# A change to a kernel

A Trainium2 kernel in Tile. Each change is traced through the code before it is run; then its result is given, and at the end why.

## The reference

~~~python
import jax, jax.numpy as jnp
from jax import lax
import numpy as np
D_MODEL = 1024
BATCH = 1
SEQ = 2048
DEPTH = 1
RET_HEADS = 8
RET_HEAD_DIM = 64
RET_WIDTH = RET_HEADS * RET_HEAD_DIM
RET_CHUNK = 128
MLA_HEADS = 8
MLA_NOPE_DIM = 64
MLA_ROPE_DIM = 32
MLA_V_DIM = 64
MLA_Q_RANK = 256
MLA_KV_RANK = 128
MLA_WIDTH = MLA_HEADS * MLA_V_DIM
MIX_WIDTH = RET_WIDTH + MLA_WIDTH
IN_WIDTH = 4 * RET_WIDTH + MLA_Q_RANK + MLA_KV_RANK + MLA_ROPE_DIM
D_FF = 2816
CONV_WIDTH = 3
Q_BLOCK = 128
ROPE_BASE = 10000.0
EPS = 1e-6
kernel_name = "hybrid_retention_mla_convffn"
def rms_norm(x, w):
    xf = x.astype(jnp.float32)
    y = xf * lax.rsqrt(jnp.mean(xf * xf, axis=-1, keepdims=True) + EPS)
    return (y * w.astype(jnp.float32)).astype(x.dtype)
def rope(x, positions):
    d = x.shape[-1]
    inv_freq = ROPE_BASE ** (-jnp.arange(0, d, 2, dtype=jnp.float32) / d)
    ang = positions.astype(jnp.float32)[..., None] * inv_freq
    if x.ndim == 4:
        ang = ang[:, :, None, :]
    cos, sin = jnp.cos(ang), jnp.sin(ang)
    xf = x.astype(jnp.float32)
    x1, x2 = xf[..., : d // 2], xf[..., d // 2:]
    return jnp.concatenate([x1 * cos - x2 * sin, x1 * sin + x2 * cos], axis=-1).astype(x.dtype)
def retention(q, k, v):
    B, S, H, dk = q.shape
    dv = v.shape[-1]
    C = RET_CHUNK
    N = S // C
    log_gamma = jnp.log1p(-jnp.power(2.0, -5.0 - jnp.arange(H, dtype=jnp.float32)))
    qc = q.astype(jnp.float32).reshape(B, N, C, H, dk)
    kc = k.astype(jnp.float32).reshape(B, N, C, H, dk)
    vc = v.astype(jnp.float32).reshape(B, N, C, H, dv)
    idx = jnp.arange(C, dtype=jnp.float32)
    diff = idx[:, None] - idx[None, :]
    decay_mask = jnp.where(diff >= 0, jnp.exp(log_gamma[:, None, None] * jnp.maximum(diff, 0.0)), 0.0)
    scores = jnp.einsum('bnihd,bnjhd->bnhij', qc, kc) * decay_mask
    o_inner = jnp.einsum('bnhij,bnjhe->bnihe', scores, vc)
    zeta = jnp.exp(log_gamma[:, None] * (C - 1.0 - idx))
    chunk_states = jnp.einsum('bnjhd,hj,bnjhe->nbhde', kc, zeta, vc)
    chunk_decay = jnp.exp(log_gamma * C)[None, :, None, None]
    def step(R, s_n):
        return chunk_decay * R + s_n, R
    _, r_prev = lax.scan(step, jnp.zeros((B, H, dk, dv), jnp.float32), chunk_states)
    r_prev = jnp.moveaxis(r_prev, 0, 1)
    xi = jnp.exp(log_gamma[:, None] * (idx + 1.0))
    o_cross = jnp.einsum('bnihd,bnhde,hi->bnihe', qc, r_prev, xi)
    return (o_inner + o_cross).reshape(B, S, H, dv)
def retention_group(q, k, v, g, positions, gn_w):
    B, S, _ = q.shape
    q = rope(q.reshape(B, S, RET_HEADS, RET_HEAD_DIM), positions)
    k = rope(k.reshape(B, S, RET_HEADS, RET_HEAD_DIM), positions) * (RET_HEAD_DIM ** -0.5)
    v = v.reshape(B, S, RET_HEADS, RET_HEAD_DIM)
    o = retention(q, k, v)
    mu = jnp.mean(o, axis=-1, keepdims=True)
    var = jnp.mean(jnp.square(o - mu), axis=-1, keepdims=True)
    o = ((o - mu) * lax.rsqrt(var + EPS)).reshape(B, S, RET_WIDTH) * gn_w.astype(jnp.float32)
    return (jax.nn.silu(g.astype(jnp.float32)) * o).astype(g.dtype)
def mla_group(c_q, c_kv, k_pe, positions, q_norm_w, w_uq, kv_norm_w, w_ukv):
    B, S, _ = c_q.shape
    H = MLA_HEADS
    q = jnp.einsum('bsr,rf->bsf', rms_norm(c_q, q_norm_w), w_uq).reshape(B, S, H, MLA_NOPE_DIM + MLA_ROPE_DIM)
    q_nope = q[..., :MLA_NOPE_DIM]
    q_pe = rope(q[..., MLA_NOPE_DIM:], positions)
    kv = jnp.einsum('bsr,rf->bsf', rms_norm(c_kv, kv_norm_w), w_ukv).reshape(B, S, H, MLA_NOPE_DIM + MLA_V_DIM)
    k_nope = kv[..., :MLA_NOPE_DIM]
    v = kv[..., MLA_NOPE_DIM:]
    k_pe = rope(k_pe, positions)
    scale = (MLA_NOPE_DIM + MLA_ROPE_DIM) ** -0.5
    N = S // Q_BLOCK
    qn_b = jnp.moveaxis(q_nope.reshape(B, N, Q_BLOCK, H, MLA_NOPE_DIM), 1, 0)
    qp_b = jnp.moveaxis(q_pe.reshape(B, N, Q_BLOCK, H, MLA_ROPE_DIM), 1, 0)
    key_pos = jnp.arange(S)
    neg = jnp.finfo(jnp.float32).min
    def block(args):
        qn, qp, blk = args
        s = (jnp.einsum('bqhd,bkhd->bhqk', qn, k_nope)
             + jnp.einsum('bqhr,bkr->bhqk', qp, k_pe)).astype(jnp.float32) * scale
        q_pos = blk * Q_BLOCK + jnp.arange(Q_BLOCK)
        s = jnp.where(key_pos[None, :] <= q_pos[:, None], s, neg)
        p = jax.nn.softmax(s, axis=-1).astype(v.dtype)
        return jnp.einsum('bhqk,bkhd->bqhd', p, v)
    o = lax.map(block, (qn_b, qp_b, jnp.arange(N)))
    return jnp.moveaxis(o, 0, 1).reshape(B, S, MLA_WIDTH)
def conv_ffn(h, w_up, conv_w, conv_b, w_down):
    S = h.shape[1]
    u = jnp.einsum('bsd,df->bsf', h, w_up)
    up = jnp.pad(u, ((0, 0), (CONV_WIDTH - 1, 0), (0, 0)))
    u = conv_b + sum(conv_w[j] * up[:, j:j + S] for j in range(CONV_WIDTH))
    gate, val = u[..., :D_FF], u[..., D_FF:]
    return jnp.einsum('bsf,fd->bsd', jax.nn.silu(gate) * val, w_down)
def setup_inputs(seed: int = 0) -> dict:
    key = jax.random.key(seed)
    ks = jax.random.split(key, 20)
    f32 = jnp.float32
    def nrm(k, shape, fan_in):
        return jax.random.normal(k, shape, f32) * (fan_in ** -0.5)
    def gain(k, shape):
        return 1.0 + 0.02 * jax.random.normal(k, shape, f32)
    x = jax.random.normal(ks[0], (BATCH, SEQ, D_MODEL), f32)
    offset = jax.random.randint(ks[1], (BATCH, 1), 0, 4096, dtype=jnp.int32)
    positions = (offset + jnp.arange(SEQ, dtype=jnp.int32)[None, :]).astype(jnp.int32)
    return {
        "x": x,
        "positions": positions,
        "attn_norm_w": gain(ks[2], (DEPTH, D_MODEL)),
        "w_in": nrm(ks[3], (DEPTH, D_MODEL, IN_WIDTH), D_MODEL),
        "ret_gn_w": gain(ks[4], (DEPTH, RET_WIDTH)),
        "mla_q_norm_w": gain(ks[5], (DEPTH, MLA_Q_RANK)),
        "w_uq": nrm(ks[6], (DEPTH, MLA_Q_RANK, MLA_HEADS * (MLA_NOPE_DIM + MLA_ROPE_DIM)), MLA_Q_RANK),
        "mla_kv_norm_w": gain(ks[7], (DEPTH, MLA_KV_RANK)),
        "w_ukv": nrm(ks[8], (DEPTH, MLA_KV_RANK, MLA_HEADS * (MLA_NOPE_DIM + MLA_V_DIM)), MLA_KV_RANK),
        "w_out": nrm(ks[9], (DEPTH, MIX_WIDTH, D_MODEL), MIX_WIDTH),
        "ffn_norm_w": gain(ks[10], (DEPTH, D_MODEL)),
        "w_up": nrm(ks[11], (DEPTH, D_MODEL, 2 * D_FF), D_MODEL),
        "conv_w": nrm(ks[12], (DEPTH, CONV_WIDTH, 2 * D_FF), CONV_WIDTH),
        "conv_b": 0.01 * jax.random.normal(ks[13], (DEPTH, 2 * D_FF), f32),
        "w_down": nrm(ks[14], (DEPTH, D_FF, D_MODEL), D_FF),
        "final_norm_w": gain(ks[15], (D_MODEL,)),
    }
def reference(x, positions, attn_norm_w, w_in, ret_gn_w, mla_q_norm_w, w_uq, mla_kv_norm_w, w_ukv,
              w_out, ffn_norm_w, w_up, conv_w, conv_b, w_down, final_norm_w):
    splits = np.cumsum([RET_WIDTH, RET_WIDTH, RET_WIDTH, RET_WIDTH, MLA_Q_RANK, MLA_KV_RANK]).tolist()
    for l in range(DEPTH):
        h = rms_norm(x, attn_norm_w[l])
        proj = jnp.einsum('bsd,df->bsf', h, w_in[l])
        r_q, r_k, r_v, r_g, c_q, c_kv, k_pe = jnp.split(proj, splits, axis=-1)
        y_ret = retention_group(r_q, r_k, r_v, r_g, positions, ret_gn_w[l])
        y_mla = mla_group(c_q, c_kv, k_pe, positions, mla_q_norm_w[l], w_uq[l],
                          mla_kv_norm_w[l], w_ukv[l])
        mixed = jnp.concatenate([y_ret, y_mla.astype(y_ret.dtype)], axis=-1)
        x = x + jnp.einsum('bsm,md->bsd', mixed, w_out[l])
        x = x + conv_ffn(rms_norm(x, ffn_norm_w[l]), w_up[l], conv_w[l], conv_b[l], w_down[l])
    return rms_norm(x, final_norm_w)
_drawn_inputs = setup_inputs
def setup_inputs(seed=0):
    import zlib
    import numpy as np
    out = dict(_drawn_inputs(seed))
    spreads = {}
    factors = {'attn_norm_w': 3.02,
     'ret_gn_w': 18.077,
     'mla_q_norm_w': 8.0,
     'mla_kv_norm_w': 8.0,
     'ffn_norm_w': 11.617,
     'conv_b': 22.642,
     'final_norm_w': 8.199}
    for name, (base, spread) in spreads.items():
        noise = np.random.default_rng([zlib.crc32(name.encode()), seed]).standard_normal(out[name].shape)
        drawn = base * np.exp(spread * noise) if base else spread * noise
        out[name] = __import__('jax').numpy.asarray(drawn.astype(out[name].dtype))
    for name, factor in factors.items():
        out[name] = (out[name] * factor).astype(out[name].dtype)
    return out
~~~

## The kernel

This version passes the check below. Parts that the changes do not touch are left out, as marked.

~~~python
import math
from contextlib import ExitStack
import numpy as np
import concourse.bacc as bacc
import concourse.bass as bass
import concourse.tile as tile
from concourse import mybir
from concourse.bass_utils import run_bass_kernel_spmd
F32 = mybir.dt.float32
F32R = mybir.dt.float32r
I32 = mybir.dt.int32
AF = mybir.ActivationFunctionType
# ... lines 13 to 15 left out
DRAM = bass.MemoryType.DRAM
P = 128
D = 1024
S = 2048
NT = S // P
KC = D // P
HALF = S // 2
TH = HALF // P
H = 8
DFF = 2816
NFB = DFF // P
# ... lines 27 to 42 left out
Z1_ORDER = (8, 12, 9, 13, 10, 14, 11, 15)
class Block:
    def __init__(self, ctx, tc, a):
        self.ctx, self.tc, self.nc, self.a = ctx, tc, tc.nc, a
    def split(self, hi, lo, src, hi_eng="act", lo_eng="pool"):
        nc = self.nc
        if hi_eng == "act":
            nc.scalar.activation(hi, src, AF.Copy)
        else:
            nc.vector.tensor_copy(hi, src)
        eng = nc.gpsimd if lo_eng == "pool" else nc.vector
        eng.tensor_tensor(lo, src, f32(hi), op=ALU.subtract)
# ... lines 55 to 59 left out
    def load_split(self, src, shape, w=None, lo_eng="pool", raw=None, prepare=None):
        n = math.prod(shape[1:])
        r = (self.raw.tile([P, D], F32, name="raw") if raw is None else raw)[:, :n]
        if w is None:
            w = self.ring.tile([P, 2, D], F32R, name="w")[:, :, :n]
# ... lines 65 to 70 left out
        self.split(w[:, 0], w[:, 1], r, "act", lo_eng)
        return w[:, 0], w[:, 1]
    def rstd(self, pool, ms, tag, mult=1.0, eps=None, more=None):
        nc = self.nc
        w = ms.shape[-1]
        m2 = 1.0 / (mult * mult)
        v = pool.tile([P, w], F32, name=f"v_{tag}")
        r = pool.tile([P, w], F32, name=f"r_{tag}")
        z = pool.tile([P, w], F32, name=f"z_{tag}")
        if more is not None:
            nc.vector.scalar_tensor_tensor(v, ms, EPS, more, op0=ALU.add, op1=ALU.add)
        elif eps is None:
            nc.vector.tensor_scalar(v, ms, m2, m2 * EPS, op0=ALU.mult, op1=ALU.add)
        else:
            nc.vector.scalar_tensor_tensor(v, ms, m2, eps, op0=ALU.mult, op1=ALU.add)
        nc.vector.tensor_scalar(r.bitcast(I32), v.bitcast(I32), -0.5, RSQRT_MAGIC, op0=ALU.mult, op1=ALU.add)
        nc.vector.tensor_tensor(z, r, r, op=ALU.mult)
        nc.vector.scalar_tensor_tensor(z, z, -0.375 * RSQRT_A, v, op0=ALU.mult, op1=ALU.mult)
        nc.vector.scalar_tensor_tensor(r, z, 0.375 * RSQRT_A * RSQRT_B, r, op0=ALU.add, op1=ALU.mult)
        nc.vector.tensor_tensor(z, r, r, op=ALU.mult)
        nc.vector.scalar_tensor_tensor(z, z, 64.0 / 9.0, v, op0=ALU.mult, op1=ALU.mult)
        nc.vector.scalar_tensor_tensor(z, z, -10.0 / 3.0, z, op0=ALU.add, op1=ALU.mult)
        nc.vector.scalar_tensor_tensor(r, z, 5.0, r, op0=ALU.add, op1=ALU.mult)
        return r
    def norm(self, xt, wb, dst=None):
        nc = self.nc
        sq = self.c1.tile([P, D], F32, name="hn")
        dst = sq if dst is None else dst
        ss = self.cs.tile([P, 1], F32, name="ss")
        nc.scalar.activation(sq, xt, AF.Square, scale=D ** -0.5, accum_out=ss)
        r = self.rstd(self.cs, ss, "n")
        nc.vector.scalar_tensor_tensor(dst, xt, r, wb, op0=ALU.mult, op1=ALU.mult)
        return dst
    def turn(self, hn, hi, lo, psum, pstag, half):
        nc = self.nc
        tp = psum.tile([P, 4, P], F32, name=pstag)
        for k in range(4):
            kc = 4 * half + k
            nc.tensor.transpose(tp[:, k, :], hn[:, kc * P:(kc + 1) * P], self.ident)
        sl = slice(4 * half, 4 * half + 4)
        self.split(hi[:, sl, :], lo[:, sl, :], tp, "act", "dve")
# ... lines 112 to 127 left out
    def rope_tables(self, t0, r):
# ... lines 129 to 131 left out
        nc.scalar.activation(self.sgnT[:, sl, 0:32], r[:, 0], AF.Sin, scale=-1.0)
# ... lines 133 to 148 left out
    def in_mm(self, out, h, W, part):
        wh, wl = W[part]
        for k in range(2):
            kc = 2 * part + k
            self.mm3(out, h[:, 0, kc, :], h[:, 1, kc, :], wh[:, k, :], wl[:, k, :], kc == 0, kc == KC - 1)
    def stage_1(self, early, late):
        nc, a, tc = self.nc, self.a, self.tc
        e1 = early.enter_context(tc.tile_pool(name="me1", bufs=1))
        e2 = early.enter_context(tc.tile_pool(name="me2", bufs=2))
        e3 = early.enter_context(tc.tile_pool(name="me3", bufs=3))
        c1 = late.enter_context(tc.tile_pool(name="m1", bufs=1, side="right"))
# ... lines 160 to 164 left out
        def load_x(pair):
            if 2 * pair < NT:
                x2 = self.ring.tile([P, 2, D], F32, name="w")
                nc.sync.dma_start(x2, a["x"][2 * pair * P:(2 * pair + 2) * P, :].rearrange("(t p) d -> p t d", p=P))
                xts[2 * pair], xts[2 * pair + 1] = x2[:, 0], x2[:, 1]
        def squares(tok, lt, ps):
            ss = e2.tile([P, 3], F32, name="ss")
            if tok < NT:
                hns[tok] = e2.tile([P, D], F32, name="hn")
                nc.scalar.activation(hns[tok], xts[tok], AF.Square, scale=D ** -0.5, accum_out=ss[:, 0:1])
            if ps is not None:
                lat = lats[lt] = e2.tile([P, 416], F32, name="lat")
                nc.scalar.activation(lat[:, 0:256], ps[:, 0:256], AF.Square, scale=256 ** -0.5, accum_out=ss[:, 1:2])
                nc.scalar.activation(lat[:, 256:384], ps[:, 256:384], AF.Square, scale=128 ** -0.5, accum_out=ss[:, 2:3])
            sl = slice(0 if tok < NT else 1, 1 if ps is None else 3)
            r = self.rstd(e2, ss[:, sl], f"n{sl.stop - sl.start}")
            if tok < NT:
                if 2 <= tok < 6:
                    hn, xt, c = hns[tok], xts.pop(tok), D // 2
                    nc.scalar.activation(hn[:, c:], xt[:, c:], AF.Copy, scale=r[:, 0:1])
                    nc.vector.scalar_tensor_tensor(hn[:, :c], xt[:, :c], r[:, 0:1], wb[:, :c], op0=ALU.mult, op1=ALU.mult)
                    nc.gpsimd.tensor_tensor(hn[:, c:], hn[:, c:], wb[:, c:], op=ALU.mult)
                else:
                    nc.vector.scalar_tensor_tensor(hns[tok], xts.pop(tok), r[:, 0:1], wb, op0=ALU.mult, op1=ALU.mult)
                if tok % 2:
                    load_x(tok // 2 + 2)
            return ps is not None and r[:, 1 - sl.start:3 - sl.start]
        def turned(tok, half):
            if tok < NT:
                if half == 0:
                    hts[tok] = e3.tile([P, 2, KC, P], F32R, name="hT")
                h = hts[tok]
                self.turn(hns[tok], h[:, 0], h[:, 1], ps_t, "tp", half)
                if half:
                    hns.pop(tok)
                    nc.sync.dma_start(f32(self.hT_s[tok]), f32(h))
        def latent(tok, ps, r):
# ... lines 202 to 207 left out
            cs = self.cosT[:, tok, 0:32:2].unsqueeze(1).broadcast_to([P, 2, 16])
            sn = self.sgnT[:, tok, 0:64:2].rearrange("p (two d) -> p two d", two=2)
            nc.vector.tensor_tensor(k1, kr, cs, op=ALU.mult)
            nc.vector.tensor_tensor(k2, kr[:, ::-1, :], sn, op=ALU.mult)
            nc.vector.tensor_tensor(lat[:, 384:416], k1.rearrange("p a b -> p (a b)"), k2.rearrange("p a b -> p (a b)"), op=ALU.add)
        def latent_turned(tok, cT, kp):
            i = tok % 4
            lat = lats.pop(tok)
# ... lines 216 to 220 left out
            self.split(cT[:, 0, :, sl], cT[:, 1, :, sl], tp[:, 0:3, :], "act", "dve")
# ... lines 222 to 233 left out
        def q_rows(j, g, cT):
            ps = ps_m.tile([P, 512], F32, name="pm")
            cs = slice(j * P, (j + 1) * P)
            for r in range(2):
                self.mm3(ps, wn[0][:, r, cs], wn[1][:, r, cs], cT[:, 0, r, :], cT[:, 1, r, :], r == 0, r == 1)
            rows_out(ps, [self.q_s[2 * j + b, g, 0:64] for b in range(2)], 64)
        us, later, flip = {}, [], [False]
        def q_rot(j, sw, g, cT, tf):
# ... lines 242 to 245 left out
            cs = slice(sw * 256 + j * P, sw * 256 + (j + 1) * P)
            for r in range(2):
                self.mm3(ps, wpe[0][:, r, cs], wpe[1][:, r, cs], cT[:, 0, r, :], cT[:, 1, r, :], r == 0, r == 1)
# ... lines 249 to 252 left out
        def k_rows(j, g, cT):
            ps = ps_m.tile([P, 512], F32, name="pm")
            cs = slice(j * P, (j + 1) * P)
            self.mm3(ps, wkv[0][:, 0, cs], wkv[1][:, 0, cs], cT[:, 0, 2, :], cT[:, 1, 2, :], True, True)
# ... lines 257 to 263 left out
        def unit():
            late = later[:]
            later.clear()
            if owed:
                f, args = owed.pop(0)
# ... lines 269 to 277 left out
        x2 = self.ring.tile([P, 2, D], F32, name="w")
# ... lines 279 to 282 left out
        wb = e1.tile([P, D], F32, name="anw")
        nc.sync.dma_start(wb, a["attn_norm_w"].broadcast_to([P, D]))
        squares(0, None, None)
        spare = self.ring.tile([P, 2, D], F32, name="w")
# ... lines 287 to 298 left out
        def turn_one():
            t, grp, rot = rots.pop(0)
# ... lines 301 to 304 left out
        for tok in range(NT):
# ... lines 306 to 318 left out
            for part in range(4):
# ... lines 320 to 340 left out
                if tok == 1:
# ... lines 342 to 345 left out
                    if part == 2:
                        wkv = self.load_split(a["w_ukv"], [P, 2, 512], c1.tile([P, 2, D], F32R, name="wkv"))
            hts.pop(tok)
# ... lines 349 to 353 left out
        latent(NT - 1, ps, squares(NT, NT - 1, ps))
        while owed or later:
            unit()
        rots.append((NT - 1, group, self.rope_fm(NT - 1, tf, e2, ps_t)))
# ... lines 358 to 378 left out
    def att_pools(self, ctx):
# ... lines 380 to 390 left out
        r = self.raw.tile([P, D], F32, name="raw")[:, :640]
# ... lines 392 to 400 left out
    def side_by_side(self, first, second, share):
        done = [0.0, 0.0]
        for cost in first:
            done[0] += cost
            while second is not None and done[1] < done[0] * share:
                step = next(second, None)
                if step is None:
# ... lines 408 to 422 left out
    def out_weights(self, kcs):
        for kc in kcs:
            wh, wl = self.load_split(self.a["w_out"][kc * P:(kc + 1) * P, :], [P, D], lo_eng="pool" if kc % 2 else "dve")
            self.Wo[kc] = [(wh[:, dh * 512:(dh + 1) * 512], wl[:, dh * 512:(dh + 1) * 512]) for dh in range(2)]
    def out_weights_att(self, kc):
        r = self.u2.rearrange("p a b -> p (a b)")
        self.nc.sync.dma_start(r, self.a["w_out"][kc * P:(kc + 1) * P, :])
        self.Wo[kc] = []
        for w, dh in zip(self.slots(1), range(2)):
            self.split(w[:, 0:512], w[:, 512:], r[:, dh * 512:(dh + 1) * 512])
            self.Wo[kc].append((w[:, 0:512], w[:, 512:]))
    def next_weights(self, p):
        self.Wr.pop(p)
# ... lines 436 to 440 left out
    def ret_stream(self):
# ... lines 442 to 450 left out
        for p in (0, 2):
            load(0)
            for ch in range(8):
                load(ch)
                for j in range(2):
# ... lines 456 to 459 left out
                    for _ in range(8):
                        yield next(it)
                        if pend is not None:
# ... lines 463 to 465 left out
                    if pend is not None:
# ... lines 467 to 469 left out
                hs.pop(ch)
# ... lines 471 to 496 left out
    def ret_chunk(self, p, ch, W, hs):
# ... lines 498 to 503 left out
        for tt in range(2):
# ... lines 505 to 513 left out
            cs = self.cosT[:, tok, :].unsqueeze(1).unsqueeze(1).broadcast_to([P, 4, 2, 32])
            sn = self.sgnT[:, tok, :].rearrange("p (two d) -> p two d", two=2).unsqueeze(1).broadcast_to([P, 4, 2, 32])
            nc.scalar.activation(vg[:, tt], ps[:, 256:512], AF.Copy)
            nc.vector.tensor_tensor(t1, X, cs, op=ALU.mult)
# ... lines 518 to 521 left out
        S = c1.tile([P, 2, 4, 2, 64], F32R, name="S")
        self.split(S[:, :, :, 0, :], S[:, :, :, 1, :], qk, "act", "pool")
        th = c1.tile([P, 2, P], F32, name="th")
        nc.scalar.activation(th, vg[:, :, P:], AF.Tanh, scale=0.5)
# ... lines 526 to 530 left out
        self.split(V[:, :, :, 0, :], V[:, :, :, 1, :], vs, "act", "pool")
# ... lines 532 to 547 left out
        for x in range(2):
# ... lines 549 to 555 left out
            self.split(SC[:, x, 0], SC[:, x, 1], ps[:, 128:512], "act", "dve")
            yield 440
        R = self.R[p]
        if ch:
# ... lines 560 to 562 left out
            self.split(Rst[:, :, 0, :], Rst[:, :, 1, :], G, "act", "pool")
# ... lines 564 to 596 left out
        nc.scalar.activation(sq, o, AF.Square, scale=0.125)
        s2 = c2.tile([P, 4], F32, name="gs2")
        nc.vector.tensor_reduce(s2, sq, axis=AX, op=ALU.add)
        r = self.rstd(c2, s2, "g", mult=0.5, eps=self.eps[:, p])
# ... lines 601 to 607 left out
        nc.scalar.activation(m, tm, AF.Copy, scale=self.gnw[:, p:p + 1])
        nc.sync.dma_start(self.mix_s[2 * ch:2 * ch + 2, :, p, :].rearrange("t p x -> p t x"), m)
        yield 220
    def att_chunk(self, h, c):
        if (h, c) not in self.kv:
            nc = self.nc
            r = self.raw.tile([P, D], F32, name="raw")
# ... lines 615 to 619 left out
            self.split(k[:, 0], k[:, 1], r[0:98, 0:512])
            v = self.vts[len(self.kv) % len(self.vts)]
            self.split(v[:, :, 64:128], v[:, :, 0:64], rv)
            self.kv[h, c] = (k, v)
        return self.kv[h, c]
    def att_max(self, h, g):
        nc, b2 = self.nc, self.b2
        q = b2.tile([98, 2, 512], F32R, name="q")
        r = self.raw.tile([P, D], F32, name="raw")
        nc.sync.dma_start(r[0:96, 0:512], self.q_s[h, g])
        self.split(q[0:96, 0], q[0:96, 1], r[0:96, 0:512])
        mx = b2.tile([P, 4, 4], F32, name="mx")
        for i in range(4):
            for c in range(g + 1):
                k, _ = self.att_chunk(h, c)
# ... lines 635 to 646 left out
        self.split(n2[:, :, 0], n2[:, :, 1], nm, "dve", "dve")
# ... lines 648 to 653 left out
    def att_group(self, h, g, q):
# ... lines 655 to 661 left out
        def score(kb):
# ... lines 663 to 674 left out
            nc.scalar.activation(pc[:, 0, r0:], ps[:, r0:], AF.Exp, scale=ATT_SCALE)
            nc.scalar.activation(ps[:, r0:], ps[:, r0:], AF.Exp, scale=ATT_SCALE)
# ... lines 677 to 686 left out
        def value(kb):
            pc, vt, r0 = pcs.pop(kb)
            mm(o2[:, r0:], lhsT=vt[:, 0:P], rhs=pc[:, 0, r0:], start=kb == 0, stop=kb == nkb - 1)
            mm(o3[0:96, r0:], lhsT=vt[:, 64:160], rhs=pc[:, 1, r0:], start=kb == 0, stop=kb == nkb - 1)
        def finish():
# ... lines 692 to 694 left out
            rd = tl[0:1]
            nc.scalar.activation(rd, dps[0:1], AF.Copy)
            nc.sync.dma_start(self.den_s[g, h].rearrange("i p -> (i p)").unsqueeze(0), rd)
# ... lines 698 to 707 left out
            if kb < nkb:
                score(kb)
            if kb >= AHEAD:
                value(kb - AHEAD)
            if kb == 1 and self.finish:
                self.finish()
                self.finish = None
            yield 650 * (kb < nkb) + 430 * (kb >= AHEAD)
        t = b2.tile([P, 512], F32, name="ot")
        nc.scalar.activation(t, o2, AF.Copy)
        tl = self.b1.tile([P, 512], F32, name="otl")
        nc.scalar.activation(tl[0:96], o3[0:96], AF.Copy)
        nc.gpsimd.tensor_tensor(t[0:64], t[0:64], tl[0:64], op=ALU.add)
        nc.sync.dma_start(self.denl_s[g, h].rearrange("i p -> (i p)").unsqueeze(0), tl[64:65])
        dn = b3.tile([P, 2, 512], F32R, name="pc")
        self.split(dn[:, 0], dn[:, 1], den, "act", "pool")
        rs = slice((h % 2) * 64, (h % 2) * 64 + 64)
        for j in range(2):
            nc.sync.dma_start(
                self.mixa_s[4 * g:4 * g + 4, j, rs, h // 2, :].rearrange("t p x -> p t x"),
                t[j * 64:(j + 1) * 64].rearrange("p (t x) -> p t x", x=P))
        self.finish = finish
    def out_pools(self, ctx):
        nc, a, tc = self.nc, self.a, self.tc
        self.mp = ctx.enter_context(tc.tile_pool(name="cm", bufs=3))
        self.c1 = ctx.enter_context(tc.tile_pool(name="c1", bufs=1))
        self.cs = ctx.enter_context(tc.tile_pool(name="cs", bufs=3))
        self.yp = ctx.enter_context(tc.tile_pool(name="cy", bufs=3))
        self.pu = ctx.enter_context(tc.tile_pool(name="pc_u", bufs=3, space=PSUM))
        self.mx = {}
        self.fnw = self.c1.tile([P, D], F32, name="rowwt")
        nc.sync.dma_start(self.fnw, a["ffn_norm_w"].broadcast_to([P, D]))
# ... lines 740 to 753 stand in the diff
        self.ret_load(t, self.raw.tile([P, 4, P], F32, name="raw"), mx[0])
        self.att_load(t, self.raw.tile([P, 2, 4, P], F32, name="raw"), self.mp.tile([P, 4, P], F32, name="rd", bufs=1), mx[1])
    def out_mm(self, pss, m, kc, start, stop):
        for dh in range(2):
            wh, wl = self.Wo[kc][dh]
            self.mm3(pss[dh], m[:, 0, kc % 4, :], m[:, 1, kc % 4, :], wh, wl, start, stop)
    def out_add(self, y, pss):
        for dh in range(2):
            ds_ = slice(dh * 512, (dh + 1) * 512)
            self.nc.vector.tensor_tensor(y[:, ds_], pss[dh], y[:, ds_], op=ALU.add)
    def out_tile(self, t):
        nc, mx = self.nc, self.mx.pop(t)
        y = self.yp.tile([P, D], F32, name="y")
        nc.sync.dma_start(y, self.a["x"][t * P:(t + 1) * P, :])
        pss = [self.pu.tile([P, 512], F32, name="u") for _ in range(2)]
        for kc in range(KC):
            self.out_mm(pss, mx[kc // 4], kc, kc == 0, kc == KC - 1)
            if kc < KC - 1:
                yield 1280
        self.out_add(y, pss)
        yield 1280
        hn = self.norm(y, self.fnw)
        self.owed = [(self.y_s[t], y), (self.hn_s[t], hn)]
    def out_stream(self):
        for t in range(TH):
            while (H - 1, t // 4) not in self.att_done:
                yield 0
            if t not in self.mx:
                self.out_load(t)
            for n, c in enumerate(self.out_tile(t)):
                if n == 3:
                    if t < TH - 1 and (H - 1, (t + 1) // 4) in self.att_done:
# ... lines 786 to 793 left out
    def ffn_pools(self, ctx):
        nc, a, tc = self.nc, self.a, self.tc
        fx = ctx.enter_context(tc.tile_pool(name="fx", bufs=1))
        self.cs = ctx.enter_context(tc.tile_pool(name="fs", bufs=1))
# ... lines 798 to 800 left out
        self.p1 = fx.tile([P, 512], F32, name="p1")
        self.cw = fx.tile([P, 2 * NFB, 4], F32, name="cw")
        self.tail = fx.tile([P, NFB, 2, 2], F32, name="tail")
        self.raws = [self.raw.tile([P, D], F32, name="raw") for _ in range(2)] + [fx.tile([P, D], F32, name=f"xr{i}") for i in range(2)]
        nc.sync.dma_start(self.cw, a["conv"])
    def slots(self, n, dtype=F32R):
        r = []
        for _ in range(n):
            w = self.ring.tile([P, 2, D], dtype, name="w")
            r += [w[:, 0], w[:, 1]]
        return r
    def aside_slots(self):
        if self.ms is None:
            self.ms = self.slots(1)
        self.ys, self.fs = self.slots(1, F32), self.slots(2, F32)
    def bank(self):
        return self.pb.tile([P, 512], F32, name="b")
    def slot_split(self, src, n, lo_eng="pool"):
        s = self.order[self.turn_ % len(self.order)]
        self.turn_ += 1
        self.split(s[:, 0:512], s[:, 512:], src, "act", lo_eng)
        return tuple(x.rearrange("p (k f) -> p k f", f=n) for x in (s[:, 0:512], s[:, 512:]))
    def token_forms(self, i, x0, x1):
        nc, F = self.nc, self.F
        b = []
        for x in (x0, x1):
            for half in range(2):
                t = self.bank()
                for k in range(4):
                    kc = 4 * half + k
                    nc.tensor.transpose(t[:, k * P:(k + 1) * P], x[:, kc * P:(kc + 1) * P], self.ident)
                b.append(t)
        b11, b21, b12, b22 = b
        t1, t2, t3, t4 = (self.u.rearrange("p a b -> p (a b)")[:, 4 + k * 512:4 + (k + 1) * 512] for k in range(4))
        sl = slice(i * P, (i + 1) * P)
        def put(n, src, lo_eng):
            self.split(F[:, n, 0, :, sl], F[:, n, 1, :, sl], src.rearrange("p (k x) -> p k x", k=4), "act", lo_eng)
        put(0, b11, "dve")
        nc.vector.tensor_copy(t4, b11)
        nc.scalar.activation(t3, b12, AF.Copy)
        nc.vector.tensor_tensor(t1, b12, t4, op=ALU.subtract)
        nc.vector.tensor_tensor(t2, b22, t1, op=ALU.subtract)
        put(1, t2, "pool")
        nc.vector.tensor_tensor(t3, b22, t3, op=ALU.subtract)
        put(6, t3, "pool")
        put(4, t1, "pool")
        nc.vector.tensor_tensor(t4, b21, t2, op=ALU.subtract)
        put(2, t4, "pool")
        put(3, b22, "dve")
        put(5, b21, "dve")
    def half_0_forms(self):
        nc, hn = self.nc, self.fs
# ... lines 853 to 898 stand in the diff
            for kc in range(4, 8):
# ... lines 900 to 918 stand in the diff
        self.token_forms(3, hn[2], hn[3])
    def up_load(self, fb):
        if fb < NFB:
            for j in range(2):
                self.nc.sync.dma_start(self.raws[(2 * fb + j + 2) % 4], self.a["w_up"][j * NFB + fb].rearrange("p k f -> p (k f)"))
    def up_start(self, half, lead=None):
        self.order, self.turn_, self.prep = self.slots(6), 0, self.all_forms(half)
        for _ in range(LEAD if lead is None else lead):
            next(self.prep)
    def all_forms(self, half):
        yield from self.weight_forms()
        for _ in range(3):
            yield
        self.down_begin(half)
        for n in range(2):
            yield from self.down_prepare(n)
    def weight_forms(self):
        nc, a = self.nc, self.a
        t1, t2 = (self.fs[0][:, k * 512:(k + 1) * 512] for k in range(2))
        sub = lambda o, x, y: nc.gpsimd.tensor_tensor(o, x, y, op=ALU.subtract)
        W = self.W = {}
        def raw(fb, j, k):
            return self.raws[(2 * fb + j + 2) % 4][:, k * 512:(k + 1) * 512]
        def put(fb, n, src):
            W[fb, n] = self.slot_split(src, P)
        for fb in range(NFB):
            self.up_load(fb + 1)
            g0, g1, v0, v1 = (raw(fb, j, k) for j in range(2) for k in range(2))
            put(fb, 0, g0)
            yield
            nc.gpsimd.tensor_tensor(t1, v0, v1, op=ALU.add)
            sub(t2, t1, g0)
            put(fb, 1, t2)
# ... lines 952 to 964 left out
    def up(self, half):
        nc, u, F, p1 = self.nc, self.u, self.F, self.p1
        ag, av = self.fs[2], self.fs[3]
        u2, u3 = self.u2[:, 0], self.u2[:, 1]
        prep = self.prep
        if half:
            for _ in range(LEAD - 4):
                next(prep)
        def product(fb, n):
            ps = self.bank()
            wh, wl = self.W.pop((fb, n))
            for kc in range(4):
                self.mm3(ps, wh[:, kc, :], wl[:, kc, :], F[:, n, 0, kc, :], F[:, n, 1, kc, :], kc == 0, kc == 3)
            next(prep, None)
            return ps
        def add(out, ps, x):
            nc.vector.tensor_tensor(out, ps, x, op=ALU.add)
        def conv(acc, fb, j):
            w0, w1, w2, b = (self.cw[:, j * NFB + fb, k:k + 1] for k in range(4))
            x = u[:, j]
            nc.scalar.activation(acc, x[:, 2:1026], AF.Identity, scale=w2, bias=b)
            nc.vector.scalar_tensor_tensor(acc, x[:, 1:1025], w1, acc, op0=ALU.mult, op1=ALU.add)
            nc.vector.scalar_tensor_tensor(acc, x[:, 0:1024], w0, acc, op0=ALU.mult, op1=ALU.add)
        owed = None
        if half == 0:
            nc.vector.memset(u[:, :, 0:2], 0.0)
        for fb in range(NFB):
            nc.scalar.activation(p1, product(fb, 0), AF.Copy)
            add(u2, product(fb, 1), p1)
            add(u3, product(fb, 6), u2)
            if owed:
                nc.sync.dma_start(*owed)
            ps = product(fb, 4)
            if half:
                nc.vector.tensor_copy(u[:, :, 0:2], self.tail[:, fb])
# ... lines 1000 to 1009 stand in the diff
            nc.scalar.activation(th, ag, AF.Tanh, scale=0.5)
            nc.vector.scalar_tensor_tensor(ag, th, 1.0, ag, op0=ALU.add, op1=ALU.mult)
            nc.vector.scalar_tensor_tensor(ag, ag, 0.5, av, op0=ALU.mult, op1=ALU.mult)
            owed = (self.g_s[half, fb], ag)
        nc.sync.dma_start(*owed)
    def down_load(self, n):
        if n < 2 * NFB:
            q, fb = divmod(n, NFB)
            self.nc.sync.dma_start(self.raws[n % 2], self.a["w_down"][fb * P:(fb + 1) * P, :])
            self.nc.sync.dma_start(self.raws[2 + n % 2][:, 0:512], self.g_s[self.half, fb][:, q * 512:(q + 1) * 512])
    def down_begin(self, half):
        self.half, self.rows = half, {}
        self.turn_ = self.turn_ % len(self.order)
        self.down_load(0)
        self.down_load(1)
    def down_prepare(self, n):
        if n < 2 * NFB:
            if n == 2 * NFB - 6 and self.half == 0:
                self.order, self.turn_ = self.order[6:], 0
            w = self.raws[n % 2]
            r = self.rows[n] = [self.slot_split(self.raws[2 + n % 2][:, 0:512], P, "dve")]
            yield
            for dh in range(2):
                r.append(self.slot_split(w[:, dh * 512:(dh + 1) * 512], 512))
                yield
            self.down_load(n + 2)
    def down(self, half, ctx):
        nc, a = self.nc, self.a
        yp = ctx.enter_context(self.tc.tile_pool(name="dy", bufs=5, side="right"))
        d1 = ctx.enter_context(self.tc.tile_pool(name="d1", bufs=2, side="right"))
        onw = d1.tile([P, D], F32, name="rowwt", bufs=1)
        nc.sync.dma_start(onw, a["final_norm_w"].broadcast_to([P, D]))
        def finish(t, y, pss):
            for dh in range(2):
                ds_ = slice(dh * 512, (dh + 1) * 512)
                nc.vector.tensor_tensor(y[:, ds_], pss[dh], y[:, ds_], op=ALU.add)
        def close(t, y):
            ss = self.cs.tile([P, 2], F32, name="ss2")
            sq = d1.tile([P, 512], F32, name="sq")
            for dh in range(2):
                nc.scalar.activation(sq, y[:, dh * 512:(dh + 1) * 512], AF.Square, scale=D ** -0.5, accum_out=ss[:, dh:dh + 1])
            y0, y1 = y[:, 0:512], y[:, 512:]
            nc.gpsimd.tensor_tensor(y0, y0, onw[:, 0:512], op=ALU.mult)
            r = self.rstd(self.cs, ss[:, 0:1], "n", more=ss[:, 1:2])
            nc.scalar.activation(y0, y0, AF.Copy, scale=r)
            nc.vector.scalar_tensor_tensor(y1, y1, r, onw[:, 512:], op0=ALU.mult, op1=ALU.mult)
            self.owed.append((a["out"][t * P:(t + 1) * P, :], y))
        def block(n, t):
            q, fb = divmod(n, NFB)
            (gh, gl), *wd = self.rows[n]
            for dh in range(2):
                wh, wl = (x[:, 0, :] for x in wd[dh])
                self.mm3(banks[t][dh], gh[:, t, :], gl[:, t, :], wh, wl, fb == 0, fb == NFB - 1)
        def prepare(n):
            for _ in self.down_prepare(n):
                pass
        for _ in self.prep:
            pass
        for q in range(2):
            t0 = half * TH + q * 4
            banks = [[self.bank() for _ in range(2)] for _ in range(4)]
            last = 4 if half and q else 1
            for fb in range(NFB - last):
                n = q * NFB + fb
                if fb == 2:
                    self.pay()
                if fb == NFB - 5:
                    ys = []
                    for t in range(4):
                        ys.append(yp.tile([P, D], F32, name="y"))
                        nc.sync.dma_start(ys[t], self.y_s[t0 + t])
                for t in range(4):
                    block(n, t)
                prepare(n + 2)
                if half == 0 and q:
                    if NFB - 6 <= fb < NFB - 2:
                        self.out_weights_att(fb - NFB + 10)
                    self.z1_early(n)
            for k in range(last - 2):
                prepare(2 * NFB - last + 2 + k)
            for t in range(4):
                for n in range((q + 1) * NFB - last, (q + 1) * NFB):
                    block(n, t)
                finish(t0 + t, ys[t], banks[t])
                if half and q:
                    close(t0 + t, ys[t])
                    self.pay()
            if not (half and q):
                prepare((q + 1) * NFB + 1)
                if half == 0 and q:
                    self.z1_early(2 * NFB - 1)
                for t in range(4):
                    close(t0 + t, ys[t])
    def run(self):
        tc, ctx = self.tc, self.ctx
        dp = ctx.enter_context(tc.tile_pool(name="scratch", bufs=1, space=DRAM))
        self.hT_s = dp.tile([NT, P, 2, KC, P], F32R, name="hT_s")
        self.q_s = dp.tile([H, 4, 96, 512], F32, name="q_s")
        self.k_s = dp.tile([H, 4, 64, 512], F32, name="k_s")
        self.kpe_s = dp.tile([4, 34, 512], F32, name="kpe_s")
        self.v_s = dp.tile([S, H * 64], F32, name="v_s")
        self.mix_s = dp.tile([NT, P, 4, P], F32, name="mix_s")
# ... lines 1112 to 1117 stand in the diff
        self.denl_s = dp.tile([4, H, 4, P], F32, name="denl_s")
        c0 = ctx.enter_context(tc.tile_pool(name="c0", bufs=1))
        self.ident = c0.tile([P, P], F32, name="ident")
        self.ring = ctx.enter_context(tc.tile_pool(name="ring", bufs=8))
        self.raw = ctx.enter_context(tc.tile_pool(name="raw", bufs=2))
        self.Wr, self.Wo, self.owed, self.ms = {}, {}, [], None
        with ExitStack() as keep, ExitStack() as right:
            c = keep.enter_context(tc.tile_pool(name="cst", bufs=1))
            self.fr = c.tile([P, 32], F32, name="fr")
            self.pt = c.tile([P, NT], F32, name="pt")
            self.pt_i = c.tile([P, NT], I32, name="pt_i")
            self.cosT = c.tile([P, NT, 32], F32, name="cos_tm")
            self.sgnT = c.tile([P, NT, 64], F32, name="sgn_tm")
            self.gam = c.tile([P, 2, 4, 2], F32, name="gam")
            self.eps = c.tile([P, 4, 4], F32, name="eps")
            self.gst = c.tile([P, 4, 2], F32, name="gst")
            self.gnw = c.tile([P, 4], F32, name="gnw")
            self.mask = c.tile([P, 256], F32, name="mask")
            self.R = [c.tile([P, 2, 64], F32, name=f"R{p}") for p in range(4)]
            self.cv = keep.enter_context(tc.tile_pool(name="cv", bufs=2))
            with ExitStack() as early:
                owed, unit = self.stage_1(early, right)
            self.ret_pools(keep)
            ret = self.ret_stream()
            while owed:
                next(ret)
                if len(self.Wr.get(1, ())) < 4:
                    self.ret_weights(1, len(self.Wr.get(1, ())))
                for _ in range(min(2, len(owed))):
                    unit()
            right.close()
            self.att_pools(right)
# ... lines 1150 to 1152 left out
            with ExitStack() as mid:
# ... lines 1154 to 1157 left out
                for _ in out:
                    pass
        self.ffn_pools(ctx)
        for half in range(2):
            with ExitStack() as forms:
                self.F = forms.enter_context(tc.tile_pool(name="tf", bufs=1, side="right")).tile([P, 7, 2, 4, 512], F32R, name="F")
                self.aside_slots()
                (self.half_1_forms if half else self.half_0_forms)()
                self.ms = None
                self.up(half)
            with ExitStack() as d:
                self.down(half, d)
def host_arrays(x, positions, attn_norm_w, w_in, ret_gn_w, mla_q_norm_w, w_uq, mla_kv_norm_w, w_ukv,
# ... lines 1171 to 1181 left out
    w_up = g(w_up)[0].reshape(KC, P, 2 * NFB, P).transpose(2, 1, 0, 3)
    conv = np.concatenate([g(conv_w)[0], g(conv_b)], 0).reshape(4, 2 * NFB, P).transpose(2, 1, 0)
    arrays = dict(
# ... lines 1185 to 1196 left out
        conv=c(conv),
# ... lines 1198 to 1219 left out
def kernel(**inputs):
# ... lines 1221 to 1223 left out
    a["out"] = nc.dram_tensor("out", (S, D), F32, kind="ExternalOutput").ap()
# ... lines 1225 to 1227 left out
    return r.results[0]["out"].reshape(1, S, D)
~~~

## The check

Each version is built for the chip and then run in the instruction-level simulator with its race detector on. The run must end, and the outputs must be finite and agree with the reference within bounds. A version can fail by a data race, a semaphore race, a deadlock, NaN or inf, wrong values, a read of memory that it has not written, or a refusal by the build. The simulator fills memory that was never written with NaN and refuses most reads of bytes that still belong to an earlier tile. Tile gives a tile its slot at its first write; tiles of one tag take their slots in the order in which the code first writes them, while other ready work may be reordered; a deadlock over slots is found when the kernel is built.

## Change 1, to the kernel above

~~~diff
--- before.py
+++ after.py
@@ -740,14 +740,18 @@
     def ret_load(self, t, r, m):
         self.nc.sync.dma_start(r, self.mix_s[t])
         self.split(m[:, 0], m[:, 1], r, "act", "pool")
-    def att_load(self, t, r, rd, m):
+    def heads_in(self, t, r, rd):
         nc = self.nc
         nc.sync.dma_start(r, self.mixa_s[t].rearrange("a p k x -> p a k x"))
         for j in range(2):
             src = self.rden_s[t // 4, :, t % 4, :].rearrange("(k two) x -> two k x", two=2)[j:j + 1]
             nc.sync.dma_start(rd[j * 64:(j + 1) * 64], src.broadcast_to([64, 4, P]))
-        nc.gpsimd.tensor_tensor(r[:, 0], r[:, 0], r[:, 1], op=ALU.add)
-        nc.gpsimd.tensor_tensor(r[:, 0], r[:, 0], rd, op=ALU.mult)
+    def heads_sum(self, r, rd):
+        self.nc.gpsimd.tensor_tensor(r[:, 0], r[:, 0], r[:, 1], op=ALU.add)
+        self.nc.gpsimd.tensor_tensor(r[:, 0], r[:, 0], rd, op=ALU.mult)
+    def att_load(self, t, r, rd, m):
+        self.heads_in(t, r, rd)
+        self.heads_sum(r, rd)
         self.split(m[:, 0], m[:, 1], r[:, 0], "act", "pool")
     def out_load(self, t):
         mx = self.mx[t] = [self.mp.tile([P, 2, 4, P], F32R, name="m") for _ in range(2)]
@@ -853,46 +857,72 @@
         def rows(i):
             for j in range(2):
                 nc.sync.dma_start(hn[2 * (i % 2) + j], self.hn_s[4 * j + i])
+        def tile_out(t):
+            m, y = self.ms[t % 2].rearrange("p (a k x) -> p a k x", a=2, k=4), self.ys[t % 2]
+            pss = [self.bank() for _ in range(2)]
+            for kc in range(4):
+                self.out_mm(pss, m, kc, kc == 0, kc == 3)
+            self.out_add(y, pss)
+            nc.sync.dma_start(self.y_s[t], y)
+            if t + 2 < NT:
+                self.z0_load(t + 2)
         for t in (8, 9):
             self.z0_load(t)
         rows(0)
         rows(1)
+        tile_out(8)
         for i in range(4):
+            if i:
+                tile_out(9 + 2 * i - 1)
+            tile_out(9 + 2 * i) if i < 3 else None
             self.token_forms(i, hn[2 * (i % 2)], hn[2 * (i % 2) + 1])
             if i < 2:
                 rows(i + 2)
             if i == 0:
                 self.up_load(0)
-            for t in (8 + 2 * i, 9 + 2 * i):
-                m, y = self.ms[t % 2].rearrange("p (a k x) -> p a k x", a=2, k=4), self.ys[t % 2]
-                pss = [self.bank() for _ in range(2)]
-                for kc in range(4):
-                    self.out_mm(pss, m, kc, kc == 0, kc == 3)
-                self.out_add(y, pss)
-                nc.sync.dma_start(self.y_s[t], y)
-                if t + 2 < NT:
-                    self.z0_load(t + 2)
+        tile_out(15)
         self.up_start(0)
     def z0_load(self, t):
         m, r = self.ms[t % 2].rearrange("p (a k x) -> p a k x", a=2, k=4), self.raws[t % 2][:, 0:512].rearrange("p (k x) -> p k x", k=4)
         self.ret_load(t, r, m)
         self.nc.sync.dma_start(self.ys[t % 2], self.a["x"][t * P:(t + 1) * P, :])
-    def z1_load(self, n, r=None):
+    def heads_load(self, n):
         t = Z1_ORDER[n]
-        r = (self.raws[n % 2] if r is None else r).rearrange("p (a k x) -> p a k x", a=2, k=4)
-        self.att_load(t, r, self.p1.rearrange("p (k x) -> p k x", k=4), self.ms[n % 2].rearrange("p (a k x) -> p a k x", a=2, k=4))
+        self.hr = self.fs[n % 2].rearrange("p (a k x) -> p a k x", a=2, k=4)
+        self.hd = self.fs[2 + n % 2].rearrange("p (a k x) -> p a k x", a=2, k=4)[:, 0]
+        self.heads_in(t, self.hr, self.hd)
+    def heads_store(self, n):
+        self.heads_sum(self.hr, self.hd)
+        self.nc.sync.dma_start(self.mixn_s[n], self.hr[:, 0])
+    def z1_load(self, n):
+        r = self.u.rearrange("p a b -> p (a b)")[:, n % 4 * 512:(n % 4 + 1) * 512].rearrange("p (k x) -> p k x", k=4)
+        m = self.ms[n % 2].rearrange("p (a k x) -> p a k x", a=2, k=4)
+        self.nc.sync.dma_start(r, self.mixn_s[n])
+        self.split(m[:, 0], m[:, 1], r, "act", "pool")
     def z1_early(self, n):
+        if n % 4 == 2 and n < 4 * TH:
+            self.heads_load(n // 4)
+        if n % 4 == 1 and 4 < n < 4 * TH + 4:
+            self.heads_store(n // 4 - 1)
         if n == 2 * NFB - 3:
             self.nc.sync.dma_start(self.u2.rearrange("p a b -> p (a b)"), self.a["ffn_norm_w"].broadcast_to([P, D]))
             self.ms = self.slots(1)
         if n >= 2 * NFB - 2:
-            k = n - (2 * NFB - 2)
-            self.z1_load(k, self.u.rearrange("p a b -> p (a b)")[:, k * D:(k + 1) * D])
+            self.z1_load(n - (2 * NFB - 2))
     def half_1_forms(self):
         nc, hn, fnw = self.nc, self.fs, self.u2.rearrange("p a b -> p (a b)")
         for n in range(2):
             nc.sync.dma_start(self.ys[n], self.y_s[Z1_ORDER[n]])
+        self.up_load(0)
         self.pay()
+        ss = {}
+        def scaled(n):
+            t = Z1_ORDER[n]
+            r = self.rstd(self.cs, ss.pop(n), "n")
+            nc.vector.scalar_tensor_tensor(hn[n % 4], self.ys[n % 2], r, fnw, op0=ALU.mult, op1=ALU.mult)
+            nc.sync.dma_start(self.y_s[t], self.ys[n % 2])
+            if n + 2 < TH:
+                nc.sync.dma_start(self.ys[n % 2], self.y_s[Z1_ORDER[n + 2]])
         for n, t in enumerate(Z1_ORDER):
             m, y = self.ms[n % 2].rearrange("p (a k x) -> p a k x", a=2, k=4), self.ys[n % 2]
             pss = [self.bank() for _ in range(2)]
@@ -900,19 +930,15 @@
                 self.out_mm(pss, m, kc, kc == 4, kc == 7)
             if n + 2 < TH:
                 self.z1_load(n + 2)
+            if n:
+                scaled(n - 1)
             self.out_add(y, pss)
-            h, ss = hn[n % 4], self.cs.tile([P, 1], F32, name="ss")
-            nc.scalar.activation(h, y, AF.Square, scale=D ** -0.5, accum_out=ss)
-            nc.sync.dma_start(self.y_s[t], y)
-            r = self.rstd(self.cs, ss, "n")
-            nc.vector.scalar_tensor_tensor(h, y, r, fnw, op0=ALU.mult, op1=ALU.mult)
-            if n + 2 < TH:
-                nc.sync.dma_start(self.ys[n % 2], self.y_s[Z1_ORDER[n + 2]])
-            if n == 1:
-                self.up_load(0)
+            ss[n] = self.cs.tile([P, 1], F32, name=f"ss{n % 2}")
+            nc.scalar.activation(hn[n % 4], y, AF.Square, scale=D ** -0.5, accum_out=ss[n])
             if n in (3, 5):
                 self.token_forms(n // 2 - 1, hn[(n - 3) % 4], hn[(n - 2) % 4])
         self.up_start(1, 1)
+        scaled(TH - 1)
         self.token_forms(2, hn[0], hn[1])
         for _ in range(3):
             next(self.prep)
@@ -1000,10 +1026,13 @@
             add(u[:, 1, 514:], ps, u3)
             add(u2, ps, u2)
             add(u[:, 1, 2:514], product(fb, 2), u3)
-            conv(av, fb, 1)
+            if fb < NFB - 1:
+                conv(av, fb, 1)
             add(u[:, 0, 514:], product(fb, 3), u2)
             add(u[:, 0, 2:514], product(fb, 5), p1)
             conv(ag, fb, 0)
+            if fb == NFB - 1:
+                conv(av, fb, 1)
             if half == 0:
                 nc.vector.tensor_copy(self.tail[:, fb], u[:, :, 1024:])
             th = u[:, 0, 2:]
@@ -1112,6 +1141,7 @@
         self.mixa_s = dp.tile([NT, 2, P, 4, P], F32, name="mixa_s")
         self.rden_s = dp.tile([4, H, 4, P], F32, name="rden_s")
         self.y_s = dp.tile([NT, P, D], F32, name="y_s")
+        self.mixn_s = dp.tile([TH, P, 4, P], F32, name="mixn_s")
         self.hn_s = dp.tile([TH, P, D], F32, name="hn_s")
         self.g_s = dp.tile([2, NFB, P, HALF], F32, name="g_s")
         self.den_s = dp.tile([4, H, 4, P], F32, name="den_s")
~~~

### Trace

1. The diff, hunk by hunk:
 - `att_load` is divided into `heads_in` (DMA of `mixa_s`, `rden_s` into `r`, `rd`) and `heads_sum` (two GpSimd ops on `r[:, 0]`).
 - `half_0_forms`: the per-token product becomes `tile_out(t)`, called around `token_forms`. It touches `ms`, `ys`, two banks of tag "b" and `y_s[t]`.
 - New `heads_load(n)` and `heads_store(n)` use `fs[n % 2]`, `fs[2 + n % 2]` and a DRAM tile `mixn_s`. `z1_load(n)` now reads `mixn_s[n]` into a 512-column piece of `u`. `z1_early` gains two conditions on `n`.
 - `half_1_forms`: `up_load(0)` moves to the front, the rstd and scaling go one token later in `scaled`, and `ss` gets tags `ss0`, `ss1`.
 - `up`: for the last `fb`, `conv(av, fb, 1)` moves after `conv(ag, fb, 0)`.
 - `run`: `mixn_s` is `[TH, P, 4, P]` in DRAM, first index 0 to 7.

2. `att_load` split. The order of the two DMAs into `rd`, the add and the multiply is the same. In `heads_store` the operands are `self.hr` and `self.hd`, F32 in SBUF, so GpSimd may touch them. `fs[...]` is a `[P, 1024]` half of a ring tile; `(a k x)` with a=2, k=4 gives x=128, and `[:, 0]` has shape `[P, 4, 128]`, which matches `rd`.

3. `half_0_forms` trips. Before the loop, `tile_out(8)` runs. At i=0 `tile_out(9)` runs, at i=1 tokens 10 and 11, at i=2 tokens 12 and 13, at i=3 token 14, and after the loop 15. Is a token used before `z0_load`? `tile_out(8)` ends with `z0_load(10)`, `tile_out(9)` with `z0_load(11)`, and so on to 15; for 14 and 15 `t + 2 < NT` is false. Every token is loaded once and consumed once, two buffers alternating. `up_load(0)` writes `raws[2]` and `raws[3]`, while `z0_load` uses `raws[0]` and `raws[1]`. This closes.

4. `up`, last block fb=21. Does the late `conv(av, 21, 1)` read changed data? It reads `u[:, 1]`; the writes in between go to `u[:, 0, ...]`. `th = u[:, 0, 2:]` is written after both convs, and `av` is read later still. The values are unchanged.

5. `half_1_forms` deferral. n=0: the Square goes to `hn[0]`, with `ss[0]`. n=1: `scaled(0)` writes `hn[0]` from `ys[0]`, stores it, and reloads `ys[0]` with token 2; then `out_add` works on `ys[1]`. n=3: `scaled(2)` has run, and `token_forms(0, hn[0], hn[1])` reads tokens 0 and 1, both scaled. n=5: `token_forms(1, hn[2], hn[3])` reads tokens 2 and 3, scaled at n=3 and n=4. After the loop `scaled(7)` precedes the printed `token_forms(2, hn[0], hn[1])`, which needs tokens 4 and 5. `fnw` is `u2`, not written here before that. The `ss0` and `ss1` tiles alternate with their pops. This closes.

6. Does `up_start(1, 1)` before `scaled(7)` take the `ys` slot too early? A ring slot is given at first write. One `next(self.prep)` reaches only `put(fb, 0, g0)`, which writes halves of `order[0]`. Counting the ring of 8: half 0 aside takes slots 1 to 4 (`ms`, `ys`, two for `fs`), `slots(6)` takes 5, 6, 7, 8, 1, 2; four `out_weights_att` take 3, 4, 5, 6; `ms` takes 7; half 1 aside takes 8, 1, 2. The next six start at 3, so `order[0]` replaces an `out_weights_att` tile and the `ys` slot 8 is the sixth. The `ys` accesses of `scaled(7)` are traced before that first write, so no cycle appears.

7. Are the `fs` tiles still alive when `heads_load` uses them? Slots 3 and 4 go to the weights of `out_weights_att`, called for fb 16 to 19, that is n=38 to 41. The last head use is `heads_store` at n=33 at most, so it comes earlier. `weight_forms` with t1, t2 in `fs[0]` has finished by the time `for _ in self.prep` at the start of `down` ends.

8. Who writes `mixn_s[n]` before `z1_load(n)`? The writers are `heads_store(n)` only, reached from `z1_early`. The loads fire under `if n % 4 == 2 and n < 4 * TH`, that is n < 32: n = 2, 6, 10, 14, 18, 22, 26, 30 give heads 0 to 7. The stores fire under `n % 4 == 1 and 4 < n < 36`: n = 5, 9, ..., 33 give `n // 4 - 1` = 0 to 7. This schedule presumes `n` starting from 2 or lower.

9. Which `n` reach `z1_early`? In `down`, the call stands inside `if half == 0 and q:`, beside `if NFB - 6 <= fb < NFB - 2`. With q=1 and last=1, fb runs 0 to 20 and n = q * 22 + fb runs 22 to 42. The later call, `self.z1_early(2 * NFB - 1)`, is n=43 under the same condition. For q=0 there is no call.

10. Might the diff alter that call? The hunk in `up` goes from old 1000 to new 1026 and adds three lines, making an offset of 29. The next hunk starts at old 1112 and new 1141, also 29. `down` lies between and has no hunk, so the guard stands.

11. Running n = 22 to 43: n=22 calls `heads_load(5)`, n=25 `heads_store(5)`, n=26 load 6, n=29 store 6, n=30 load 7, n=33 store 7. n=34 and 38 fail `n < 32`; n=37 and 41 fail `n < 36`. Heads 0 to 4 are never loaded, so `mixn_s[0]` to `mixn_s[4]` are never written anywhere.

12. First reader: at n=42, `n >= 2 * NFB - 2` calls `z1_load(0)`, which DMAs `self.mixn_s[0]` into `u[:, 0:512]` and splits it into `ms[0]`. n=43 does the same for `mixn_s[1]`. `half_1_forms` reads entries 2 to 7; 2, 3 and 4 are unwritten as well. Tile orders a read after writes it knows, but here no write exists to order against.

13. Weighing. Steps 3 to 7 close. Steps 8 to 12 leave a fault certain on every schedule: five of eight DRAM pieces are read without ever being written, first in the `z1_load(0)` DMA. The NaN fill would carry through the split and matmuls into `y`, but the unwritten read comes first. The forecast is a failure through a read of never-written memory, with NaN as the other name for the same event.

Verdict before the run: it reads memory that it has not written, or goes out of bounds (chance of passing: 3 in 100).

### Result

The version produced NaN or inf.

~~~text
NonfiniteError: mixn_s_66 has 65536 nan elements, 100%
~~~

## Trying a fix

Step 11 found this fault. `mixn_s_66` is the DRAM tile `mixn_s`, and 65536 elements are one `P * 4 * P` piece, all NaN. The calls must cover n = 2 to 33, including the closing block n = 21, whose `heads_store(4)` a loop-only repair would miss.

~~~diff
--- before.py
+++ after.py
@@ -1111,6 +1111,6 @@
                     block(n, t)
                 prepare(n + 2)
-                if half == 0 and q:
-                    if NFB - 6 <= fb < NFB - 2:
+                if half == 0:
+                    if q and NFB - 6 <= fb < NFB - 2:
                         self.out_weights_att(fb - NFB + 10)
                     self.z1_early(n)
@@ -1126,6 +1126,6 @@
             if not (half and q):
                 prepare((q + 1) * NFB + 1)
-                if half == 0 and q:
-                    self.z1_early(2 * NFB - 1)
+                if half == 0:
+                    self.z1_early((q + 1) * NFB - 1)
                 for t in range(4):
                     close(t0 + t, ys[t])
~~~

With half 0 calling `z1_early` for every n from 0 to 43, loads run at 2, 6, ..., 30 and stores at 5, 9, ..., 33, so all eight pieces are written before n = 42. The `fs` halves are idle after `self.prep` is drained and keep their slots until n = 38. No new tile is added. The remaining risk is a second fault in the deferred work of `half_1_forms`, which the NaN may have hidden. Chance of passing: 91 in 100.

The patched version passed the check.

The patched version passed in the simulator; it was not run on a chip. The patch cures the fault: entries 0 to 4 of `mixn_s` now get their writes, and no order is added beyond what those copies need. It gives up no part of the change. The forecast's "second fault in the deferred work of `half_1_forms`" did not show. Neither hunk was run alone, though the count for n = 21 calls for the second. The code shows no further place to mend.

## Why change 1 failed

The deciding rule is that a DRAM piece needs a writer that runs before its first read; it comes from the code, and the NaN fill from the statement of the check. Before the change, `z1_early` only did work for n of 41 and above, so the guard on q left nothing out, and `z1_load` read `mixa_s` and `rden_s` directly, with no copy in between.

A chip would be harmed too: five of eight entries would bring whatever DRAM held into the sums (not run).

The trace in hindsight. The forecast had the cause right and the kind named second. Step 13 put "a failure through a read of never-written memory" first and NaN "as the other name for the same event"; the run reported NaN, and the verdict line left that name out. Steps 8, 9, 11 and 12 decided the case, and their counts hold. The offsets of 29 in step 10 recount correctly. The pass of the patched version bears out that the omitted calls were the fault. It keeps the reordering examined in steps 3 to 6 and passes with it.

To carry over. When work keyed to a loop counter is added to a helper, list the counter values its existing call sites really pass, including calls outside the loop, and check that every scratch entry is stored before its first load.
